# A change to a kernel

A Trainium2 kernel in Tile. Each change is traced through the code before it is run; then its result is given, and at the end why.

## The inputs

From the reference program:

~~~python
D_MODEL = 1024
BATCH = 1
SEQ = 2048
DEPTH = 1
CHUNK = 64
LRU_WIDTH = 512
LRU_HEADS = 8
LRU_HEAD_DIM = LRU_WIDTH // LRU_HEADS
LRU_CONV_WIDTH = 4
LRU_C = 8.0
GMLP_WIDTH = 512
GMLP_GROUPS = 4
GMLP_GROUP_DIM = GMLP_WIDTH // GMLP_GROUPS
GMLP_BLOCK = 128
MIX_WIDTH = LRU_WIDTH + GMLP_WIDTH
IN_COLS = 2 * LRU_WIDTH + 2 * GMLP_WIDTH
D_FF = 3 * D_MODEL
FFN_CONV_WIDTH = 3
N_MOD = 6
EPS = 1e-6
kernel_name = "hybrid_rglru_gmlp_convffn_block"
_first_inputs = setup_inputs
_narrow_inputs = setup_inputs
~~~

The reference program's inputs, by name, type and shape:

~~~text
x: float32 [1, 2048, 1024]
c: float32 [1, 1024]
w_ada: float32 [1, 1024, 6144]
b_ada: float32 [1, 6144]
g_mix_pre: float32 [1, 1024]
g_mix_post: float32 [1, 1024]
w_in: float32 [1, 1024, 2048]
conv_w: float32 [1, 4, 512]
conv_b: float32 [1, 512]
w_rgate: float32 [1, 8, 64, 64]
b_rgate: float32 [1, 8, 64]
w_igate: float32 [1, 8, 64, 64]
b_igate: float32 [1, 8, 64]
lru_a: float32 [1, 512]
v_norm_g: float32 [1, 512]
v_norm_b: float32 [1, 512]
w_spatial: float32 [1, 4, 128, 128]
b_spatial: float32 [1, 4, 128]
g_lru_out: float32 [1, 512]
g_gmlp_out: float32 [1, 512]
w_out: float32 [1, 1024, 1024]
g_ffn_pre: float32 [1, 1024]
g_ffn_post: float32 [1, 1024]
w_up: float32 [1, 1024, 6144]
ffn_conv_w: float32 [1, 3, 6144]
ffn_conv_b: float32 [1, 6144]
w_down: float32 [1, 3072, 1024]
~~~

## The kernel

This version passes the check below. Parts that the changes do not touch are left out, as marked.

~~~python
from contextlib import ExitStack
import numpy as np
import concourse.bass as bass
import concourse.tile as tile
from concourse import mybir
from concourse._compat import with_exitstack
from concourse.masks import make_identity
F32 = mybir.dt.float32
F32R = mybir.dt.float32r
AF = mybir.ActivationFunctionType
ALU = mybir.AluOpType
P = 128
D = 1024
SEQ = 2048
ND = D // P
TC = 512
NC = SEQ // TC
FT = 1024
NFC = SEQ // FT
NF = 24
GROUPS = [(0, 1), (1, 1), (2, 2), (4, 2), (6, 1), (7, 1)]
EPS = 1e-6
_COLS = [("c", 8), ("b_ada", 48), ("g_mix_pre", 8), ("g_mix_post", 8), ("conv_w", 16), ("conv_b", 4),
         ("b_rgate", 4), ("b_igate", 4), ("lru_a", 4), ("g_lru_out", 4), ("g_gmlp_out", 4),
         ("g_ffn_pre", 8), ("g_ffn_post", 8), ("ffn_conv_w", 144), ("ffn_conv_b", 48), ("v_norm_g", 4)]
_OFF = {}
# ... lines 27 to 30 left out
NCOL = _n
@with_exitstack
def block_kernel(ctx: ExitStack, tc: tile.TileContext, xt, cols, rows, wada, wada_r, win_k, win_s, win_v, wgate, wsp, wout, wup, wdown, out):
    nc = tc.nc
    const = ctx.enter_context(tc.tile_pool(name="const", bufs=1))
    tp = hp = ctx.enter_context(tc.tile_pool(name="tp", bufs=36))
    wp = ctx.enter_context(tc.tile_pool(name="wp", bufs=8))
    rw = ctx.enter_context(tc.tile_pool(name="rw", bufs=4))
    lp = ctx.enter_context(tc.tile_pool(name="lp", bufs=3))
    rp = ctx.enter_context(tc.tile_pool(name="rp", bufs=6))
    sp = ctx.enter_context(tc.tile_pool(name="sp", bufs=1))
    mixer_ps = ExitStack()
    ps = mixer_ps.enter_context(tc.tile_pool(name="ps", bufs=4, space=bass.MemoryType.PSUM))
    dram = ctx.enter_context(tc.tile_pool(name="dram", bufs=1, space=bass.MemoryType.DRAM))
    vec, act, pool, pe, sync = nc.vector, nc.scalar, nc.gpsimd, nc.tensor, nc.sync
    def t4(name):
        return tp.tile([P, 2, 512], F32, tag="t4", name=name)
    def y4(name):
        return tp.tile([P, 2, 512], F32R, tag="t4", name=name)
    def h4(name):
        return hp.tile([P, 2, 512], F32R, tag="t4", name=name)
    def psum(name):
        return ps.tile([P, 2, 512], F32, tag="ps", name=name)
    banks = []
    def bank(name):
        return banks[0].tile([P, 512], F32, tag="pf", name=name) if banks else psum(name)[:, 0]
    def bc2(ap):
        return ap.unsqueeze(1).broadcast_to([P, 2, 512])
    def ks(ts, k):
        return ts[k // 2][:, k % 2]
    bg = []
    def tick():
        for g in list(bg):
            try:
                next(g)
            except StopIteration:
                bg.remove(g)
    def drain(*gens):
        for g in gens or list(bg):
            for _ in g:
                pass
            if g in bg:
                bg.remove(g)
    def start(*gens):
        bg.extend(gens)
        return gens
    def wait(n):
        for _ in range(n):
            yield
    prm = const.tile([P, NCOL], F32, name="prm")
    sync.dma_start(out=prm, in_=cols)
    def col(name, j=0):
        o = _OFF[name] + j
        return prm[:, o:o + 1]
    def colr(name, j, n):
        o = _OFF[name] + j
        return prm[:, o:o + n]
    onesf = tp.tile([P, P], F32, tag="t4", name="onesf")
    vec.memset(onesf, 1.0 / D)
    onesD = const.tile([P, P], F32R, name="onesD")
    vec.tensor_copy(out=onesD, in_=onesf)
    ident = const.tile([P, P], F32, name="ident")
    make_identity(nc, ident)
    one = const.tile([P, 1], F32, name="one")
    vec.memset(one, 1.0)
    epst = const.tile([P, 1], F32, name="epst")
    vec.memset(epst, EPS)
    mhalf = const.tile([P, 4], F32, name="mhalf")
    pool.memset(mhalf, -0.5)
    x2d = dram.tile([NFC, P, ND, FT], F32, name="x2d")
    gd = dram.tile([NFC, P, NF, FT], F32, name="gd")
    o2d = dram.tile([2, P, 4, 2, 512], F32, name="o2d")
    def split(hi, lo, src, eng, leng=None):
        if eng == "act":
            act.copy(out=hi, in_=src)
        elif eng == "pool":
            pool.tensor_scalar(out=hi, in0=src, scalar1=1.0, scalar2=0.0, op0=ALU.mult, op1=ALU.add)
        else:
            vec.tensor_copy(out=hi, in_=src)
        (leng or vec).tensor_tensor(out=lo, in0=src, in1=hi.bitcast(F32), op=ALU.subtract)
    def weight(src, shape, name, eng="act", leng=None, mk=None, ahead=200, mkraw=None):
        with tc.high_priority(offset=ahead):
            raw = mkraw(f"{name}_r") if mkraw else rw.tile(shape, F32, tag="wraw", name=f"{name}_r")
            sync.dma_start(out=raw, in_=src)
            if mk is None:
                hi = wp.tile(shape, F32R, tag="w", name=f"{name}_h")
                lo = wp.tile(shape, F32R, tag="w", name=f"{name}_l")
            else:
                hi, lo = mk(shape, f"{name}_h"), mk(shape, f"{name}_l")
            split(hi, lo, raw, eng, leng)
        return hi, lo
    kept = {}
    def weight_once(key, src, shape, name, leng):
        if key in kept:
            with tc.high_priority(offset=200):
                hi = wp.tile(shape, F32R, tag="w", name=f"{name}_h")
                lo = wp.tile(shape, F32R, tag="w", name=f"{name}_l")
# ... lines 128 to 131 left out
        kept[key] = [dram.tile(shape, F32, name=f"kept_{key[0]}{key[1]}_{q}") for q in range(2)]
# ... lines 133 to 135 left out
    def h_like(shape, name):
        return hp.tile(shape, F32R, tag="t4", name=name)
    def mm3(out, w, m, first, last):
        (wh, wl), (mh, ml) = w, m
        pe.matmul(out=out, lhsT=wh, rhs=mh, start=first, stop=False)
        pe.matmul(out=out, lhsT=wh, rhs=ml, start=False, stop=False)
        pe.matmul(out=out, lhsT=wl, rhs=mh, start=False, stop=last)
    def mm3x2(outs, w, ms, first, last):
        (wh, wl) = w
        for o, (mh, ml) in zip(outs, ms):
            pe.matmul(out=o, lhsT=wh, rhs=mh, start=first, stop=False)
            pe.matmul(out=o, lhsT=wh, rhs=ml, start=False, stop=False)
        for o, (mh, ml) in zip(outs, ms):
            pe.matmul(out=o, lhsT=wl, rhs=mh, start=False, stop=last)
    def rms_split(ssum, name, n=512):
        with tc.high_priority(offset=100):
            shl = y4(f"{name}_hl")
            split(shl[:, 0, :n], shl[:, 1, :n], ssum, "dve")
        return shl
    def rms_bcast(shl, scale, name, tag="r2", bufs=2, n=512):
        pt = bank(f"{name}_m")
        for q in range(2):
            pe.matmul(out=pt[:, :n], lhsT=onesD, rhs=shl[:, q, :n], start=(q == 0), stop=(q == 1))
        r = rp.tile([P, 512], F32, tag="r", name=f"{name}_r")
        with tc.high_priority(offset=100):
            act.activation(out=r[:, :n], in_=pt[:, :n], func=AF.Sqrt, scale=scale, bias=epst)
            vec.reciprocal(out=r[:, :n], in_=r[:, :n])
        return r
    class SumSq:
        def __init__(self, name, eng=None):
            self.acc, self.name, self.n, self.eng = None, name, 0, eng or pool
        def add(self, t):
            s = t4(f"{self.name}_s{self.n}")
            self.n += 1
            act.activation(out=s, in_=t, func=AF.Square)
            if self.acc is None:
                self.acc = s
            else:
                self.eng.tensor_tensor(out=self.acc, in0=self.acc, in1=s, op=ALU.add)
        def done(self):
            a = self.acc
            vec.tensor_tensor(out=a[:, 0], in0=a[:, 0], in1=a[:, 1], op=ALU.add)
            return rms_split(a[:, 0], self.name)
    def load_x(src, c, j, name, mk=None):
        x = mk(f"{name}_{j}") if mk else lp.tile([P, 2, 512], F32, tag="ld", name=f"{name}_{j}")
        sync.dma_start(out=x, in_=src[c // 2, :, 2 * j:2 * j + 2, (c % 2) * 512:(c % 2) * 512 + 512])
        return x
    rx = {}
    h = {}
    def x_rms(c, late=2):
        q = SumSq(f"n{c}")
        for j in range(4):
            q.add(load_x(xt, c, j, f"xq{c}"))
            yield
        yield
        hl = q.done()
        yield from wait(late)
        rx[c] = rms_bcast(hl, 1.0, f"n{c}", "rr", 4)
    def build_h(src, c, hl, s, sh, name):
        hi, lo = hl
        r = rx[c]
        for j in range(4):
            x = load_x(src, c, j, name)
            hi.append(h4(f"{name}hi{j}"))
            lo.append(h4(f"{name}lo{j}"))
            for b in range(2):
                d = 2 * j + b
                vec.scalar_tensor_tensor(out=x[:, b], in0=x[:, b], scalar=s[:, d:d + 1], in1=r, op0=ALU.mult, op1=ALU.mult)
                act.activation(out=hi[j][:, b], in_=x[:, b], func=AF.Identity, bias=sh[:, d:d + 1])
            for b in range(2):
                d = 2 * j + b
                vec.scalar_tensor_tensor(out=lo[j][:, b], in0=x[:, b], scalar=sh[:, d:d + 1], in1=hi[j][:, b].bitcast(F32), op0=ALU.add, op1=ALU.subtract)
            yield
    cact = const.tile([P, 8], F32, name="cact")
    act.activation(out=cact, in_=colr("c", 0, 8), func=AF.Silu)
    modc = const.tile([P, 48], F32, name="modc")
    modv = modc.rearrange("p (m k) -> p m k", k=8)
    bav = colr("b_ada", 0, 48).rearrange("p (m k) -> p m k", k=8)
    def ada_task(m, pause=0):
        acc = tp.tile([P, 8, P], F32, tag="t4", name=f"ada_m{m}")
        flat = acc.rearrange("p k c -> p (k c)")
        for kt in range(8):
            w = lp.tile([P, 8 * P], F32, tag="ld", name=f"wada_{m}_{kt}")
            sync.dma_start(out=w, in_=wada_r[m - 2, kt])
            if kt == 0:
                vec.tensor_scalar(out=flat, in0=w, scalar1=cact[:, 0:1], scalar2=None, op0=ALU.mult)
            else:
                vec.scalar_tensor_tensor(out=flat, in0=w, scalar=cact[:, kt:kt + 1], in1=flat, op0=ALU.mult, op1=ALU.add)
            yield from wait(1 + pause)
        yield from wait(5)
        o = modv[:, m]
        for q in range(2):
            pt = bank(f"adaps_m{m}_{q}").rearrange("p (b c) -> p b c", c=P)
            for kb in range(4):
                pe.transpose(out=pt[:, kb], in_=acc[:, 4 * q + kb], identity=ident)
            vec.tensor_reduce(out=o[:, 4 * q:4 * q + 4], in_=pt, axis=mybir.AxisListType.X, op=ALU.add)
        vec.tensor_tensor(out=o, in0=o, in1=bav[:, m], op=ALU.add)
    sm = const.tile([P, 8], F32, name="sm")
    shm = modc[:, 0:8]
    gm = const.tile([P, 8], F32, name="gm")
    sf = const.tile([P, 8], F32, name="sf")
    shf = modc[:, 24:32]
    gf = const.tile([P, 8], F32, name="gf")
    tails = const.tile([P, NC, 4, 3], F32, name="tails")
    hlast = const.tile([P, NC, 4], F32, name="hlast")
    m8sp = const.tile([P, 4], F32, name="m8sp")
    p4sp = const.tile([P, 4], F32, name="p4sp")
    def softplus():
        la = colr("lru_a", 0, 4)
        e1, e2, e3, e4, spl = [const.tile([P, 4], F32, name=f"spt{i}") for i in range(5)]
        vec.scalar_tensor_tensor(out=e1, in0=la, scalar=-1.0, in1=la, op0=ALU.mult, op1=ALU.max)
        act.activation(out=e2, in_=e1, func=AF.Exp, scale=-1.0)
        vec.tensor_scalar(out=e3, in0=e2, scalar1=2.0, scalar2=None, op0=ALU.add)
        vec.reciprocal(out=e3, in_=e3)
        vec.tensor_tensor(out=e2, in0=e2, in1=e3, op=ALU.mult)
        vec.tensor_tensor(out=e3, in0=e2, in1=e2, op=ALU.mult)
        nt = 9
        vec.tensor_scalar(out=e4, in0=e3, scalar1=1.0 / (2 * nt + 1), scalar2=1.0 / (2 * nt - 1), op0=ALU.mult, op1=ALU.add)
        for n in range(nt - 2, -1, -1):
            vec.tensor_tensor(out=e4, in0=e4, in1=e3, op=ALU.mult)
            vec.tensor_scalar(out=e4, in0=e4, scalar1=1.0 / (2 * n + 1), scalar2=None, op0=ALU.add)
        vec.tensor_tensor(out=e4, in0=e4, in1=e2, op=ALU.mult)
        vec.tensor_scalar(out=e1, in0=la, scalar1=-1.0, scalar2=0.0, op0=ALU.mult, op1=ALU.max)
        vec.scalar_tensor_tensor(out=spl, in0=e4, scalar=2.0, in1=e1, op0=ALU.mult, op1=ALU.add)
        vec.tensor_scalar(out=m8sp, in0=spl, scalar1=-8.0, scalar2=None, op0=ALU.mult)
        vec.tensor_scalar(out=p4sp, in0=spl, scalar1=4.0, scalar2=None, op0=ALU.mult)
    cm = {}
    def mixer_consts():
        graw = lp.tile([P, 8, P], F32, tag="ld", name="graw")
        sync.dma_start(out=graw, in_=wgate)
        ghi = tp.tile([P, 8, P], F32R, tag="t4", name="ghi")
        glo = tp.tile([P, 8, P], F32R, tag="t4", name="glo")
        split(ghi, glo, graw, "pool")
        vb = lp.tile([P, 2, 512], F32, tag="ld", name="vb")
        sync.dma_start(out=vb, in_=rows.partition_broadcast(P))
        bw = t4("bw")
        sync.dma_start(out=bw[:, 1], in_=wsp)
        wsT = bw[:, 1].rearrange("p (g i) -> p g i", i=P)
        vec.memset(wsT[64:P, :, 0:64], 0.0)
        pt = psum("bsp")
        for g in range(4):
            pe.matmul(out=pt[:, 0, g * P:(g + 1) * P], lhsT=vb[:, 0, g * P:(g + 1) * P], rhs=wsT[:, g], start=True, stop=True)
        vec.tensor_tensor(out=bw[:, 0], in0=pt[:, 0], in1=vb[:, 1], op=ALU.add)
        cm.update(ghi=ghi, glo=glo, bsp=bw[:, 0], wsT=wsT)
    Y, HU = {}, {}
    last = {}
    def zmm(c, out, w, k):
        hi, lo = h[c]
        mm3(out, (w[0][:, k], w[1][:, k]), (ks(hi, k), ks(lo, k)), k == 0, k == 7)
    def zblock(c, b, out):
        w = weight_once(("s", b), win_s[b], [P, 8, P], f"win{c}_{b}", pool if b % 2 else vec)
        for k in range(8):
            zmm(c, out, w, k)
    def lru_conv(c, blk, pb, ab):
        w = [col("conv_w", t * 4 + blk) for t in range(4)]
        act.activation(out=ab, in_=pb, func=AF.Identity, scale=w[3], bias=col("conv_b", blk))
        for t, s in ((2, 1), (1, 2), (0, 3)):
            vec.scalar_tensor_tensor(out=ab[:, s:], in0=pb[:, :512 - s], scalar=w[t], in1=ab[:, s:], op0=ALU.mult, op1=ALU.add)
        if c < NC - 1:
            vec.tensor_copy(out=tails[:, c, blk], in_=pb[:, 509:512])
        if c > 0:
            tl = tails[:, c - 1, blk]
            for t, s in ((2, 1), (1, 2), (0, 3)):
                vec.scalar_tensor_tensor(out=ab[:, :s], in0=tl[:, 3 - s:], scalar=w[t], in1=ab[:, :s], op0=ALU.mult, op1=ALU.add)
# ... lines 300 to 313 left out
    def lru_scan(c):
        H = HU[c][0]
# ... lines 316 to 335 left out
    def lru_gate_out(c, j, pt):
        g = t4(f"gg{c}_{j}")
        last["gelu"] = act.activation(out=g, in_=pt, func=AF.Gelu_apprx_tanh)
        return g
    def v_proj(c):
# ... lines 341 to 354 left out
        V = []
# ... lines 356 to 360 left out
    def v_norm(c, V):
        st = sp.tile([P, 4, 6], F32, tag="bst", name=f"bst{c}")
        ag = sp.tile([P, 4, 2], F32, tag="bag", name=f"bag{c}")
        rv = sp.tile([P, 4], F32, tag="rv", name=f"rv{c}")
# ... lines 365 to 367 left out
        vec.tensor_scalar(out=rv, in0=ag[:, :, 1], scalar1=EPS, scalar2=None, op0=ALU.add)
        pool.tensor_tensor(out=rv, in0=rv, in1=mhalf, op=ALU.pow)
        nm = sp.tile([P, 4], F32, tag="nm", name=f"nm{c}")
        vec.scalar_tensor_tensor(out=nm, in0=ag[:, :, 0], scalar=-1.0, in1=rv, op0=ALU.mult, op1=ALU.mult)
# ... lines 372 to 389 left out
    def mixer_z(c, first=None):
        gates = []
        if first is None:
            A = []
            for j in range(2):
                pt = psum(f"lx{c}_{j}")
                a = t4(f"xc{c}_{j}")
                for b in range(2):
                    zblock(c, 2 * j + b, pt[:, b])
                    if b:
                        for e in range(2):
                            lru_conv(c, 2 * j + e, pt[:, e], a[:, e])
                    tick()
                A.append(a)
                gates.append(lru_gates(c, j, a))
                next(gates[j])
            G = []
        else:
            A, G = first
            for j in range(2):
                gates.append(lru_gates(c, j, A[j]))
                next(gates[j])
        V = v_proj(c)
        for j in range(len(G), 2):
            pt = psum(f"lg{c}_{j}")
            for b in range(2):
                zblock(c, 4 + 2 * j + b, pt[:, b])
                tick()
            G.append(lru_gate_out(c, j, pt))
        for g in gates:
            for _ in g:
                pass
        with tc.issue_after(last["gate"].ins):
            v_norm(c, V)
        lru_scan(c)
        U = HU[c][1]
        for j in range(2):
            pool.tensor_tensor(out=HU[c][0][j], in0=HU[c][0][j], in1=G[j], op=ALU.mult)
        for j in range(2):
            pt = psum(f"u{c}_{j}")
            for b in range(2):
                zblock(c, 8 + 2 * j + b, pt[:, b])
                tick()
            u = t4(f"uu{c}_{j}")
            act.activation(out=u, in_=pt, func=AF.Gelu_apprx_tanh)
            U.append(u)
        spatial(c, V, U)
    def norm_scale(c, late=2):
        qs = []
        for tiles, name in zip(HU[c], (f"rl{c}", f"rg{c}")):
            qs.append(SumSq(name))
            for t in tiles:
                qs[-1].add(t)
            yield
        hls = [q.done() for q in qs]
        yield from wait(late)
        rs = [rms_bcast(hl, 2.0, f"r{n}{c}") for n, hl in zip("lg", hls)]
        yield
        for tiles, gname, r in zip(HU[c], ("g_lru_out", "g_gmlp_out"), rs):
            for j in range(2):
# ... lines 450 to 452 left out
                yield
    def norm_split(c):
        Y[c] = []
        mk = y4 if c == NC - 1 else h4
        for tiles, name in zip(HU[c], (f"rl{c}", f"rg{c}")):
            for j in range(2):
                yt = mk(f"{name}h{j}"), mk(f"{name}l{j}")
                split(yt[0], yt[1], tiles[j], "act")
                Y[c].append(yt)
                yield
    def mixer_norm(c, late=2):
        yield from norm_scale(c, late)
        yield from norm_split(c)
    def mixer_out(c, late=False):
        Yt = Y[c]
        O = []
        q = SumSq(f"rp{c}")
        for j in range(4):
            pt = psum(f"o{c}_{j}")
            for b in range(2):
                wh, wl = weight_once(("o", 2 * j + b), wout[2 * j + b], [P, 8, P], f"wout{c}_{j}_{b}", pool if b else vec)
                for k in range(8):
                    mm3(pt[:, b], (wh[:, k], wl[:, k]), (Yt[k // 2][0][:, k % 2], Yt[k // 2][1][:, k % 2]), k == 0, k == 7)
                tick()
            o = t4(f"oo{c}_{j}")
            act.copy(out=o, in_=pt)
            q.add(o)
            if late:
                sync.dma_start(out=o2d[c - 2, :, j], in_=o)
            else:
                O.append(o)
        return O, q
    rlate = {}
    def late_rms(c, q):
        hl = q.done()
        yield
        rlate[c] = rms_bcast(hl, 1.0, f"rp{c}")
    def late_post(c):
        r = rlate[c]
        q = SumSq(f"rq{c}")
        for j in range(4):
            x = load_x(xt, c, j, f"xr{c}")
            o = t4(f"ol{c}_{j}")
            sync.dma_start(out=o, in_=o2d[c - 2, :, j])
            for b in range(2):
                vec.scalar_tensor_tensor(out=o[:, b], in0=o[:, b], scalar=gm[:, 2 * j + b:2 * j + b + 1], in1=r, op0=ALU.mult, op1=ALU.mult)
            vec.tensor_tensor(out=o, in0=o, in1=x, op=ALU.add)
            sync.dma_start(out=x2d[c // 2, :, 2 * j:2 * j + 2, (c % 2) * 512:(c % 2) * 512 + 512], in_=o)
            q.add(o)
            yield
        hl = q.done()
        yield
        rq[c] = hl
    rq = {}
    def mixer_post(c, O, q):
        yield
        hl = q.done()
        yield from wait(2)
        r = rms_bcast(hl, 1.0, f"rp{c}")
        q = SumSq(f"rq{c}")
        for j in range(4):
            x = load_x(xt, c, j, f"xr{c}")
            for b in range(2):
                o = O[j][:, b]
                vec.scalar_tensor_tensor(out=o, in0=o, scalar=gm[:, 2 * j + b:2 * j + b + 1], in1=r, op0=ALU.mult, op1=ALU.mult)
            pool.tensor_tensor(out=O[j], in0=O[j], in1=x, op=ALU.add)
            sync.dma_start(out=x2d[c // 2, :, 2 * j:2 * j + 2, (c % 2) * 512:(c % 2) * 512 + 512], in_=O[j])
            q.add(O[j])
            yield
        yield
        hl = q.done()
        yield from wait(6)
        rx[c] = rms_bcast(hl, 1.0, f"rq{c}", "rr", 4)
    def h_task(c, rms=True):
        if rms:
            yield from x_rms(c)
            yield
        h[c] = ([], [])
        yield from build_h(xt, c, h[c], sm, shm, f"x{c}")
    wk, adat, acc0, adap = {}, {}, {}, {}
    def first_ada(kb, n):
        adat[kb] = []
        o = sum(2 * m for k, m in GROUPS if k < kb)
        for q in range(2 * n):
            t = t4(f"ada{kb}_{q}")
            sync.dma_start(out=t, in_=wada[o + q].rearrange("p (a c) -> p a c", a=2))
            t = t.rearrange("p a c -> p (a c)").rearrange("p (t c) -> p t c", c=256 * n)
            adat[kb] += [t[:, i] for i in range(4 // n)]
    def first_acc(kb, n, kts):
        for kt in kts:
            w = adat[kb][kt]
            if kb not in acc0:
                acc0[kb] = t4(f"acc0_{kb}")[:, 0, :256 * n]
                vec.tensor_scalar(out=acc0[kb], in0=w, scalar1=cact[:, kt:kt + 1], scalar2=None, op0=ALU.mult)
            else:
                vec.scalar_tensor_tensor(out=acc0[kb], in0=w, scalar=cact[:, kt:kt + 1], in1=acc0[kb], op0=ALU.mult, op1=ALU.add)
    def first_pe(kb, kts):
        adap[kb] = psum(f"adap{kb}")
        for kt in kts:
            for m in range(2):
                pe.matmul(out=adap[kb][:, m, 0:1], lhsT=adat[kb][kt][:, m * P:(m + 1) * P], rhs=cact[:, kt:kt + 1], start=(kt == kts[0]), stop=False)
        for m in range(2):
            pe.matmul(out=adap[kb][:, m, 0:1], lhsT=acc0[kb][:, m * P:(m + 1) * P], rhs=one, start=False, stop=True)
    def first_tr(kb, n):
        adap[kb] = psum(f"adap{kb}")
        for i in range(2 * n):
            last["tr"] = pe.transpose(out=adap[kb][:, 0, i * P:(i + 1) * P], in_=acc0[kb][:, i * P:(i + 1) * P], identity=ident)
    def first_mod(kb, n, half):
        o, bias = modv[:, 0:2, kb:kb + n], bav[:, 0:2, kb:kb + n]
        if half:
            vec.tensor_tensor(out=o, in0=adap[kb][:, :, 0:1], in1=bias, op=ALU.add)
        else:
            vec.tensor_reduce(out=o, in_=adap[kb][:, 0, 0:256 * n].rearrange("p (m k c) -> p m k c", k=n, c=P), axis=mybir.AxisListType.X, op=ALU.add)
            vec.tensor_tensor(out=o, in0=o, in1=bias, op=ALU.add)
        vec.scalar_tensor_tensor(out=sm[:, kb:kb + n], in0=modc[:, 8 + kb:8 + kb + n], scalar=1.0, in1=colr("g_mix_pre", kb, n), op0=ALU.add, op1=ALU.mult)
    def first_w(kb):
        raw = t4(f"wk{kb}_r").rearrange("p a c -> p (a c)")[:, :6 * P].rearrange("p (b c) -> p b c", c=P)
        sync.dma_start(out=raw, in_=win_k[kb])
        wk[kb] = [raw]
    def first_wsplit(kb):
        w = [wp.tile([P, 8, P], F32R, tag="w", name=f"wk{kb}_{t}")[:, :6] for t in ("whi", "wlo")]
        split(*w, wk[kb][0], "act", pool)
        wk[kb] = w
    def first_xr(kb, eng):
        x = ks(x0, kb)
        eng.tensor_tensor(out=x, in0=x, in1=rx[0], op=ALU.mult)
    def first_h(kb):
        if kb % 2 == 0:
            hi.append(h4(f"x0hi{kb}"))
            lo.append(h4(f"x0lo{kb}"))
        x = ks(x0, kb)
        act.activation(out=x, in_=x, func=AF.Identity, scale=sm[:, kb:kb + 1], bias=shm[:, kb:kb + 1])
        act.copy(out=ks(hi, kb), in_=x)
    def first_lo(kb):
        vec.tensor_tensor(out=ks(lo, kb), in0=ks(x0, kb), in1=ks(hi, kb).bitcast(F32), op=ALU.subtract)
    def first_z(kb, bs):
        for b in bs:
            w = wk[kb]
            mm3(fp[b // 2][:, b % 2], (w[0][:, b], w[1][:, b]), (ks(hi, kb), ks(lo, kb)), kb == 0, kb == 7)
    def first_z_after(kb):
        with tc.issue_after(last["tr"].ins):
            first_z(kb, range(6))
    def ahead(f, *a):
        with tc.high_priority(offset=40):
            f(*a)
# ... lines 598 to 608 left out
    for j, x in enumerate(x0):
        sq.append(hp.tile([P, 2, 512], F32, tag="t4", name=f"n0_s{j}"))
        act.activation(out=sq[j], in_=x, func=AF.Square)
    vec.tensor_tensor(out=sq[1], in0=sq[1], in1=sq[0], op=ALU.add)
    vec.tensor_tensor(out=sq[1], in0=sq[1], in1=sq[2], op=ALU.add)
    vec.tensor_tensor(out=sq[3][:, 0], in0=sq[3][:, 0], in1=sq[3][:, 1], op=ALU.add)
# ... lines 615 to 617 left out
    rx[0] = rp.tile([P, 512], F32, tag="r", name="n0_r")
    act.activation(out=rx[0], in_=n0[:, 0], func=AF.Sqrt, scale=1.0, bias=epst)
    vec.reciprocal(out=rx[0], in_=rx[0])
# ... lines 621 to 646 left out
    ahead(first_tr, 2, 2)
    ahead(first_mod, 2, 2, False)
    first_z_after(1)
    ahead(first_wsplit, 2)
# ... lines 651 to 655 left out
    first_z(2, range(6))
    ahead(first_xr, 4, pool)
    ahead(first_xr, 5, pool)
    ahead(first_lo, 3)
    ahead(first_acc, 4, 2, range(2, 8))
    ahead(first_tr, 4, 2)
    ahead(first_mod, 4, 2, False)
    first_z_after(3)
    ahead(first_wsplit, 4)
# ... lines 665 to 669 left out
    first_z(4, range(6))
    ahead(first_xr, 6, pool)
    ahead(first_xr, 7, pool)
    ahead(first_lo, 5)
    ahead(first_acc, 6, 1, range(3, 8))
    ahead(first_tr, 6, 1)
    ahead(first_mod, 6, 1, False)
    first_z_after(5)
    ahead(first_wsplit, 6)
# ... lines 679 to 682 left out
    ahead(first_tr, 7, 1)
    ahead(first_mod, 7, 1, False)
    first_z_after(6)
    ahead(first_wsplit, 7)
# ... lines 687 to 692 left out
    for j in range(2):
        a = t4(f"xc0_{j}")
        for b in range(2):
            lru_conv(0, 2 * j + b, fp[j][:, b], a[:, b])
        A0.append(a)
    G0 = [lru_gate_out(0, 0, fp[2])]
    ht = start(h_task(1))
    for _ in range(2):
        tick()
    m2, = start(ada_task(2, 2))
    mixer_z(0, (A0, G0))
    drain(*ht)
    for c in range(1, NC):
        nt = start(mixer_norm(0) if c == 1 else norm_split(c - 1))
        xr = start(x_rms(c + 1, 8)) if c + 1 < NC else ()
        mixer_z(c)
        drain(*xr, *nt)
        if c == 1:
            m3, = start(ada_task(3, 1))
        if c == 2:
            m4, = start(ada_task(4, 1))
        if c + 1 < NC:
            ht = start(h_task(c + 1, False), norm_scale(c, 3))
            O, q = mixer_out(c - 1)
            drain(*ht)
            if c == 1:
                drain(m2)
                vec.tensor_tensor(out=gm, in0=modc[:, 16:24], in1=colr("g_mix_post", 0, 8), op=ALU.mult)
            start(mixer_post(c - 1, O, q))
    drain()
    vec.scalar_tensor_tensor(out=sf, in0=modc[:, 32:40], scalar=1.0, in1=colr("g_ffn_pre", 0, 8), op0=ALU.add, op1=ALU.mult)
    H2 = {}
    PLAIN = 2
    hs = dram.tile([NFC, 2, 4, P, 2, 512], F32, name="hs")
    wkd = dram.tile([NF, 7, P, 2, 4, P], F32, name="wkd")
    def put(C, i, o, x):
        hl = h4(f"h{o}_{C}{i}h"), h4(f"h{o}_{C}{i}l")
        split(hl[0], hl[1], x, "act")
        H2.setdefault(C, {}).setdefault(o, [None, None])[i] = hl
    def normed(C, t, j, name):
        x = load_x(x2d, 2 * C + t, j, name)
        for b in range(2):
            d = 2 * j + b
            vec.scalar_tensor_tensor(out=x[:, b], in0=x[:, b], scalar=sf[:, d:d + 1], in1=rx[2 * C + t], op0=ALU.mult, op1=ALU.mult)
            act.activation(out=x[:, b], in_=x[:, b], func=AF.Identity, bias=shf[:, d:d + 1])
        return x
    def h2_plain(C, i):
        for q, (o, t, j) in enumerate((("11", 0, i), ("12", 0, i + 2), ("21", 1, i), ("22", 1, i + 2))):
            x = normed(C, t, j, f"xf{C}{i}{o}")
            put(C, i, o, x)
            act.dma_start(out=hs[C, i, q], in_=x)
            yield
    def h2_sums(C, i, get, plain=()):
        a21 = get(1, i, "21")
        a22 = get(1, i + 2, "22")
        if plain:
            put(C, i, "22", a22)
        yield
        vec.tensor_tensor(out=a22, in0=a22, in1=a21, op=ALU.add)
        put(C, i, "s1", a22)
        yield
        a11 = get(0, i, "11")
        if plain:
            put(C, i, "11", a11)
        yield
        vec.tensor_tensor(out=a22, in0=a22, in1=a11, op=ALU.subtract)
        put(C, i, "s2", a22)
        yield
        vec.tensor_tensor(out=a11, in0=a11, in1=a21, op=ALU.subtract)
        put(C, i, "s3", a11)
        yield
        a12 = get(0, i + 2, "12")
        if plain:
            put(C, i, "12", a12)
        yield
        vec.tensor_tensor(out=a12, in0=a12, in1=a22, op=ALU.subtract)
        put(C, i, "s4", a12)
    def from_store(C, i):
        def get(t, j, o):
            x = lp.tile([P, 2, 512], F32, tag="ld", name=f"hs{C}{i}{o}")
            sync.dma_start(out=x, in_=hs[C, i, ("11", "12", "21", "22").index(o)])
            return x
        return get
    def from_x2(C, i):
        return lambda t, j, o: normed(C, t, j, f"xf{C}{i}{o}")
    ftails = const.tile([P, 2 * NF, 2], F32, name="ftails")
    def f_tile(name):
        return tp.tile([P, FT], F32, tag="t4", name=name)
    def e_tile(name):
        return rp.tile([P, 512], F32, tag="r", name=name)
    def piece(src, name):
        t = wp.tile([P, 2, 4, P], F32R, tag="w", name=name)
        split(t[:, 0], t[:, 1], src, "act")
        return t
    def conv(C, blk, R):
        a = f_tile(f"a{C}_{blk}")
        w = [col("ffn_conv_w", t * 48 + blk) for t in range(3)]
        act.activation(out=a, in_=R, func=AF.Identity, scale=w[2], bias=col("ffn_conv_b", blk))
        for t, s in ((1, 1), (0, 2)):
            vec.scalar_tensor_tensor(out=a[:, s:], in0=R[:, :FT - s], scalar=w[t], in1=a[:, s:], op0=ALU.mult, op1=ALU.add)
        if C == 0:
            act.copy(out=ftails[:, blk], in_=R[:, FT - 2:FT])
        else:
            for t, s in ((1, 1), (0, 2)):
                vec.scalar_tensor_tensor(out=a[:, :s], in0=ftails[:, blk, 2 - s:], scalar=w[t], in1=a[:, :s], op0=ALU.mult, op1=ALU.add)
        return a
    def raw_up(C, f):
        wg, wv = [rw.tile([P, 8, P], F32, tag="wraw", name=f"wu{q}{C}_{f}") for q in "gv"]
        sync.dma_start(out=wg, in_=wup[f])
        sync.dma_start(out=wv, in_=wup[NF + f])
        return wg[:, :4], wg[:, 4:], wv[:, :4], wv[:, 4:]
    PIECES = ("11", "t1", "t2", "21", "22", "t3", "t4")
    def up_weights(C, f):
        n = f"{C}_{f}"
        w = {}
        if C == 1 and f >= PLAIN:
            with tc.high_priority(offset=200):
                for q, k in enumerate(PIECES):
                    if q % 3 == 2:
                        w[k] = rw.tile([P, 2, 4, P], F32R, tag="wraw", name=f"wr{k}_{n}")
                    else:
                        w[k] = wp.tile([P, 2, 4, P], F32R, tag="w", name=f"w{k}_{n}")
                    sync.dma_start(out=w[k].bitcast(F32), in_=wkd[f, q])
            return w
        with tc.high_priority(offset=200):
            b11, b21, b12, b22 = raw_up(C, f)
            t = lp.tile([P, 2, 4, P], F32, tag="ld", name=f"wt{n}")
            t2, t1 = t[:, 0], t[:, 1]
            w["11"] = piece(b11, f"w11_{n}")
            pool.tensor_tensor(out=t1, in0=b12, in1=b11, op=ALU.subtract)
            w["t1"] = piece(t1, f"wt1_{n}")
            pool.tensor_tensor(out=t2, in0=b22, in1=t1, op=ALU.subtract)
            w["t2"] = piece(t2, f"wt2_{n}")
            w["21"] = piece(b21, f"w21_{n}")
            pool.tensor_tensor(out=b12, in0=b22, in1=b12, op=ALU.subtract)
            w["22"] = piece(b22, f"w22_{n}")
            w["t3"] = piece(b12, f"wt3_{n}")
            pool.tensor_tensor(out=t2, in0=b21, in1=t2, op=ALU.subtract)
            w["t4"] = piece(t2, f"wt4_{n}")
        if C == 0:
            for q, k in enumerate(PIECES):
                sync.dma_start(out=wkd[f, q], in_=w[k].bitcast(F32))
        return w
    def prod(C, pt, a, w, first=True, last=True, more=False):
        for k in range(4):
            hi, lo = H2[C][a][k // 2]
            wh, wl, mh, ml = w[:, 0, k], w[:, 1, k], hi[:, k % 2], lo[:, k % 2]
            pe.matmul(out=pt, lhsT=wh, rhs=mh, start=first and not more and k == 0, stop=False, skip_group_check=more)
            pe.matmul(out=pt, lhsT=wh, rhs=ml, start=False, stop=False, skip_group_check=more)
            pe.matmul(out=pt, lhsT=wl, rhs=mh, start=False, stop=last and k == 3, skip_group_check=more)
    def gated(C, f, v, g):
        act.activation(out=g, in_=g, func=AF.Gelu_apprx_tanh)
        vec.tensor_tensor(out=g, in0=g, in1=v, op=ALU.mult)
        sync.dma_start(out=gd[C, :, f], in_=g)
    def up_plain(C, f):
        n = f"{C}_{f}"
        with tc.high_priority(offset=200):
            b11, b21, b12, b22 = raw_up(C, f)
            w = {k: piece(b, f"w{k}_{n}") for k, b in (("12", b12), ("22", b22), ("11", b11), ("21", b21))}
        R = []
        for c in "21":
            r = f_tile(f"R{c}{n}")
            for t in range(2):
                pt = bank(f"up{c}{t}{n}")
                prod(C, pt, f"{t + 1}1", w["1" + c], last=False)
                prod(C, pt, f"{t + 1}2", w["2" + c], first=False)
                act.copy(out=r[:, 512 * t:512 * t + 512], in_=pt)
            R.append(conv(C, NF * (c == "2") + f, r))
            tick()
        gated(C, f, *R)
    def up_pair(C, f):
        n = f"{C}_{f}"
        w = up_weights(C, f)
        pa = bank(f"upa{n}")
        prod(C, pa, "11", w["11"])
        m1 = e_tile(f"m1{n}")
        act.copy(out=m1, in_=pa)
        pc = bank(f"upc{n}")
        prod(C, pc, "s1", w["t1"])
        m5 = e_tile(f"m5{n}")
        act.copy(out=m5, in_=pc)
        yield
        prod(C, pa, "s2", w["t2"], more=True)
        x0 = e_tile(f"x0{n}")
        act.copy(out=x0, in_=pa)
        Rg, Rv = f_tile(f"Rg{n}"), f_tile(f"Rv{n}")
        pb = bank(f"upb{n}")
        prod(C, pb, "12", w["21"])
        vec.tensor_tensor(out=Rg[:, :512], in0=pb, in1=m1, op=ALU.add)
        prod(C, pc, "s4", w["22"], more=True)
        vec.tensor_tensor(out=Rv[:, :512], in0=pc, in1=x0, op=ALU.add)
        prod(C, pa, "s3", w["t3"], more=True)
        vec.tensor_tensor(out=Rv[:, 512:], in0=pa, in1=m5, op=ALU.add)
        v = conv(C, NF + f, Rv)
        yield
        prod(C, pa, "22", w["t4"], more=True)
        act.copy(out=Rg[:, 512:], in_=pa)
        g = conv(C, f, Rg)
        gated(C, f, v, g)
    def up_phase(C, f0, on=lambda f: None):
        before = None
        for f in range(f0, NF):
            on(f)
            g = up_pair(C, f)
            next(g)
            if before:
                drain(before)
            next(g)
            before = g
            tick()
        drain(before)
    done = []
    def down(C, t):
        n = f"{C}{t}"
        sl = slice(512 * t, 512 * t + 512)
        pts = {}
        G, W = {}, {}
        def operands(f):
            if f % 2 == 0:
                with tc.high_priority(offset=150):
                    raw = rw.tile([P, 2, 512], F32, tag="wraw", name=f"gr{n}_{f}")
                    sync.dma_start(out=raw, in_=gd[C, :, f:f + 2, sl])
                    hl = [wp.tile([P, 2, 512], F32R, tag="w", name=f"g{q}{n}_{f}") for q in "hl"]
                    split(hl[0], hl[1], raw, "act")
                for b in range(2):
                    G[f + b] = hl[0][:, b], hl[1][:, b]
            W[f] = weight(wdown[f], [P, 8, P], f"wd{n}_{f}", ahead=150)
        def mm(f, d):
            if d not in pts:
                pts[d] = bank(f"dn{n}_{d}")
            wh, wl = W[f]
            mm3(pts[d], (wh[:, d], wl[:, d]), G[f], f == 0, f == NF - 1)
        O, acc = [], []
        end = C == NFC - 1 and t == 1
        def evict(d):
            if d % 2 == 0:
                O.append(t4(f"fo{n}_{d}"))
            acc.append(e_tile(f"fs{n}_{d}"))
            act.activation(out=acc[-1], in_=pts[d], func=AF.Square)
            o = O[-1][:, d % 2]
            if end and d % 2:
                vec.tensor_copy(out=o, in_=pts[d])
            else:
                act.copy(out=o, in_=pts[d])
            if d:
                vec.tensor_tensor(out=acc[0], in0=acc[0], in1=acc[-1], op=ALU.add)
        for f in range(2):
            operands(f)
            for d in range(7):
                mm(f, d)
            tick()
        while done:
            drain(done.pop(0))
        for f in range(2):
            mm(f, 7)
        for f in range(2, NF - 2):
            operands(f)
            for d in range(8):
                mm(f, d)
            tick()
        for f in range(NF - 2, NF):
            operands(f)
        for d in range(8):
            for f in range(NF - 2, NF):
                mm(f, d)
            evict(d)
            tick()
        hl = rms_split(acc[0], f"fr{n}")
        if end:
            copied = sync.dma_start(out=out[C, :, :, sl], in_=x2d[C, :, :, sl])
        def final():
            r = rms_bcast(hl, 1.0, f"fr{n}")
            yield
            for j in range(4):
                if not end:
                    xr = lp.tile([P, 2, 512], F32, tag="ld", name=f"fx{n}_{j}")
                    sync.dma_start(out=xr, in_=x2d[C, :, 2 * j:2 * j + 2, sl])
                for b in range(2):
                    o = O[j][:, b]
                    vec.scalar_tensor_tensor(out=o, in0=o, scalar=gf[:, 2 * j + b:2 * j + b + 1], in1=r, op0=ALU.mult, op1=ALU.mult)
                if end:
                    add = pool.dma_start(out=out[C, :, 2 * j:2 * j + 2, sl], in_=O[j], accum_op=ALU.add)
                    tc.add_manual_dep(add.ins, copied.ins.name, mybir.DependencyInfo(mybir.DependencyClass.Sync, mybir.DependencyReason.DATA), reason="residual in place")
                    continue
                vec.tensor_tensor(out=O[j], in0=O[j], in1=xr, op=ALU.add)
                sync.dma_start(out=out[C, :, 2 * j:2 * j + 2, sl], in_=O[j])
                yield
        done.append(final())
    def late_chunks():
        yield from late_rms(NC - 1, q3)
        for c in (NC - 2, NC - 1):
            yield
            yield from late_post(c)
            yield
            rx[c] = rms_bcast(rq[c], 1.0, f"rq{c}")
    nt = start(mixer_norm(NC - 1, 2))
    for _ in range(2):
        tick()
    nt += start(h2_plain(0, 0))
    O, q = mixer_out(NC - 2, True)
    drain(*nt)
    lt = start(late_rms(NC - 2, q))
    nt = start(h2_plain(0, 1), h2_sums(0, 0, from_store(0, 0)))
    O, q3 = mixer_out(NC - 1, True)
    drain(*lt, *nt)
    mixer_ps.close()
    banks.append(ctx.enter_context(tc.tile_pool(name="pf", bufs=8, space=bass.MemoryType.PSUM)))
    st = start(h2_sums(0, 1, from_store(0, 1)))
    for f in range(PLAIN):
        for _ in range(2):
            tick()
        up_plain(0, f)
    drain(*st)
    up_phase(0, PLAIN, lambda f: start(late_chunks()) if f == PLAIN + 1 else None)
    drain()
    for t in range(2):
        start(h2_sums(1, t, from_x2(1, t), True), *(() if t else (ada_task(5, 1),)))
        down(0, t)
        drain()
        if t == 0:
            vec.tensor_tensor(out=gf, in0=modc[:, 40:48], in1=colr("g_ffn_post", 0, 8), op=ALU.mult)
    up_phase(1, 0, lambda f: [drain(done.pop(0)) for _ in done[:]] if f == 1 else None)
    for t in range(2):
        down(1, t)
    for g in done:
        drain(g)
_OUTS = [((NFC, P, ND, FT), "float32")]
def _layout(i):
    a = {k: np.asarray(v) for k, v in i.items()}
    x = a["x"][0]
    r = {}
    r["xt"] = x.reshape(NFC, FT, ND, P).transpose(0, 3, 2, 1)
    def cc(v):
        return np.asarray(v).reshape(-1, P).T
    parts = {"c": a["c"][0]}
    for k, _ in _COLS[1:]:
        parts[k] = a[k][0].reshape(-1)
    r["cols"] = np.concatenate([cc(parts[k]) for k, _ in _COLS], axis=1)
    r["rows"] = np.stack([a["v_norm_b"][0], a["b_spatial"][0].reshape(-1)], axis=0)
    w = a["w_ada"][0].reshape(8, P, 6, 8, P)
    first = []
    for kb, n in GROUPS:
        t = w[:, :, 0:2, kb:kb + n].transpose(1, 0, 2, 3, 4).reshape(P, 2 * n, 1024)
        first += [t[:, q] for q in range(2 * n)]
    first = np.stack(first, axis=0)
    rest = w[:, :, 2:].reshape(8, P, 4, D).transpose(2, 0, 1, 3)
    r["wada"] = first
# ... lines 1040 to 1044 left out
    g = np.zeros((2, 4, 2, 64, 2, 64), np.float32)
    for q, k in enumerate(("w_rgate", "w_igate")):
        wg = a[k][0].reshape(4, 2, 64, 64)
        for s in range(2):
# ... lines 1049 to 1052 left out
    r["wup"] = a["w_up"][0].reshape(8, P, 48, P).transpose(2, 1, 0, 3)
    r["wdown"] = a["w_down"][0].reshape(NF, P, ND, P)
    return {k: np.ascontiguousarray(v) for k, v in r.items()}
_ARGS = ["xt", "cols", "rows", "wada", "wada_r", "win_k", "win_s", "win_v", "wgate", "wsp", "wout", "wup", "wdown"]
def kernel(**inputs):
    import concourse.bacc as _bacc
    import concourse.tile as _tile
    from concourse import mybir as _mybir
    from concourse.bass_utils import run_bass_kernel_spmd as _run
    nc = _bacc.Bacc("TRN2", target_bir_lowering=False, num_devices=1, dynamic_dma_scratch_size=2048)
    lay = _layout(inputs)
    arrays, args = {}, []
    for name in _ARGS:
        a = lay[name]
        arrays[f"in_{name}_dram"] = a
        args.append(nc.dram_tensor(f"in_{name}_dram", a.shape, _mybir.dt.from_np(a.dtype), kind="ExternalInput").ap())
    for i, (shape, dtype) in enumerate(_OUTS):
        dt = _mybir.dt.from_np(np.dtype(dtype))
        args.append(nc.dram_tensor(f"out_{i}_dram", shape, dt, kind="ExternalOutput").ap())
    with _tile.TileContext(nc, schedule_with_timeline_sim=True) as tc:
        block_kernel(tc, *args)
    r = _run(nc, [arrays], core_ids=[0])
# ... lines 1075 to 1077 left out
~~~

## The check

Each version is built for the chip and then run in the instruction-level simulator with its race detector on. The run must end, and the outputs must be finite and agree with the reference within bounds. A version can fail by a data race, a semaphore race, a deadlock, NaN or inf, wrong values, a read of memory that it has not written, or a refusal by the build. The simulator fills memory that was never written with NaN and refuses most reads of bytes that still belong to an earlier tile. Tile gives a tile its slot at its first write; tiles of one tag take their slots in the order in which the code first writes them, while other ready work may be reordered; a deadlock over slots is found when the kernel is built.

## Change 1, to the kernel above

~~~diff
--- before.py
+++ after.py
@@ -224,11 +224,15 @@
             yield from wait(1 + pause)
         yield from wait(5)
         o = modv[:, m]
-        for q in range(2):
-            pt = bank(f"adaps_m{m}_{q}").rearrange("p (b c) -> p b c", c=P)
-            for kb in range(4):
-                pe.transpose(out=pt[:, kb], in_=acc[:, 4 * q + kb], identity=ident)
-            vec.tensor_reduce(out=o[:, 4 * q:4 * q + 4], in_=pt, axis=mybir.AxisListType.X, op=ALU.add)
+        if banks:
+            pts = [bank(f"adaps_m{m}_{q}").rearrange("p (b c) -> p b c", c=P) for q in range(2)]
+        else:
+            pts = [psum(f"adaps_m{m}").rearrange("p q (b c) -> p (q b) c", c=P)]
+        n = 8 // len(pts)
+        for kb in range(8):
+            pe.transpose(out=pts[kb // n][:, kb % n], in_=acc[:, kb], identity=ident)
+        for q, pt in enumerate(pts):
+            vec.tensor_reduce(out=o[:, n * q:n * q + n], in_=pt, axis=mybir.AxisListType.X, op=ALU.add)
         vec.tensor_tensor(out=o, in0=o, in1=bav[:, m], op=ALU.add)
     sm = const.tile([P, 8], F32, name="sm")
     shm = modc[:, 0:8]
@@ -475,7 +479,8 @@
                     mm3(pt[:, b], (wh[:, k], wl[:, k]), (Yt[k // 2][0][:, k % 2], Yt[k // 2][1][:, k % 2]), k == 0, k == 7)
                 tick()
             o = t4(f"oo{c}_{j}")
-            act.copy(out=o, in_=pt)
+            with tc.high_priority(offset=60 if late else 0):
+                act.copy(out=o, in_=pt)
             q.add(o)
             if late:
                 sync.dma_start(out=o2d[c - 2, :, j], in_=o)
@@ -703,7 +708,7 @@
     mixer_z(0, (A0, G0))
     drain(*ht)
     for c in range(1, NC):
-        nt = start(mixer_norm(0) if c == 1 else norm_split(c - 1))
+        nt = start(mixer_norm(0, 4) if c == 1 else norm_split(c - 1))
         xr = start(x_rms(c + 1, 8)) if c + 1 < NC else ()
         mixer_z(c)
         drain(*xr, *nt)
@@ -747,29 +752,33 @@
         a22 = get(1, i + 2, "22")
         if plain:
             put(C, i, "22", a22)
+        else:
+            a11 = get(0, i, "11")
+            a12 = get(0, i + 2, "12", True)
         yield
         vec.tensor_tensor(out=a22, in0=a22, in1=a21, op=ALU.add)
         put(C, i, "s1", a22)
         yield
-        a11 = get(0, i, "11")
         if plain:
+            a11 = get(0, i, "11")
             put(C, i, "11", a11)
-        yield
+            yield
         vec.tensor_tensor(out=a22, in0=a22, in1=a11, op=ALU.subtract)
         put(C, i, "s2", a22)
         yield
         vec.tensor_tensor(out=a11, in0=a11, in1=a21, op=ALU.subtract)
         put(C, i, "s3", a11)
         yield
-        a12 = get(0, i + 2, "12")
         if plain:
+            a12 = get(0, i + 2, "12")
             put(C, i, "12", a12)
-        yield
+            yield
         vec.tensor_tensor(out=a12, in0=a12, in1=a22, op=ALU.subtract)
         put(C, i, "s4", a12)
     def from_store(C, i):
-        def get(t, j, o):
-            x = lp.tile([P, 2, 512], F32, tag="ld", name=f"hs{C}{i}{o}")
+        def get(t, j, o, other=False):
+            n = f"hs{C}{i}{o}"
+            x = t4(n) if other else lp.tile([P, 2, 512], F32, tag="ld", name=n)
             sync.dma_start(out=x, in_=hs[C, i, ("11", "12", "21", "22").index(o)])
             return x
         return get
@@ -816,19 +825,17 @@
             return w
         with tc.high_priority(offset=200):
             b11, b21, b12, b22 = raw_up(C, f)
-            t = lp.tile([P, 2, 4, P], F32, tag="ld", name=f"wt{n}")
-            t2, t1 = t[:, 0], t[:, 1]
             w["11"] = piece(b11, f"w11_{n}")
-            pool.tensor_tensor(out=t1, in0=b12, in1=b11, op=ALU.subtract)
-            w["t1"] = piece(t1, f"wt1_{n}")
-            pool.tensor_tensor(out=t2, in0=b22, in1=t1, op=ALU.subtract)
-            w["t2"] = piece(t2, f"wt2_{n}")
+            pool.tensor_tensor(out=b11, in0=b12, in1=b11, op=ALU.subtract)
+            w["t1"] = piece(b11, f"wt1_{n}")
+            pool.tensor_tensor(out=b12, in0=b22, in1=b12, op=ALU.subtract)
             w["21"] = piece(b21, f"w21_{n}")
-            pool.tensor_tensor(out=b12, in0=b22, in1=b12, op=ALU.subtract)
+            pool.tensor_tensor(out=b11, in0=b22, in1=b11, op=ALU.subtract)
+            w["t2"] = piece(b11, f"wt2_{n}")
             w["22"] = piece(b22, f"w22_{n}")
             w["t3"] = piece(b12, f"wt3_{n}")
-            pool.tensor_tensor(out=t2, in0=b21, in1=t2, op=ALU.subtract)
-            w["t4"] = piece(t2, f"wt4_{n}")
+            pool.tensor_tensor(out=b21, in0=b21, in1=b11, op=ALU.subtract)
+            w["t4"] = piece(b21, f"wt4_{n}")
         if C == 0:
             for q, k in enumerate(PIECES):
                 sync.dma_start(out=wkd[f, q], in_=w[k].bitcast(F32))
@@ -902,28 +909,34 @@
             tick()
         drain(before)
     done = []
+    od = dram.tile([P, ND, 512], F32, name="od")
     def down(C, t):
         n = f"{C}{t}"
         sl = slice(512 * t, 512 * t + 512)
         pts = {}
         G, W = {}, {}
+        end = C == NFC - 1 and t == 1
+        by_dram = C == 0 and t == 1
+        last_f = 4 if end else 2
         def operands(f):
             if f % 2 == 0:
                 with tc.high_priority(offset=150):
                     raw = rw.tile([P, 2, 512], F32, tag="wraw", name=f"gr{n}_{f}")
                     sync.dma_start(out=raw, in_=gd[C, :, f:f + 2, sl])
-                    hl = [wp.tile([P, 2, 512], F32R, tag="w", name=f"g{q}{n}_{f}") for q in "hl"]
+                    if f >= NF - last_f and end:
+                        hl = [h4(f"g{q}{n}_{f}") for q in "hl"]
+                    else:
+                        hl = [wp.tile([P, 2, 512], F32R, tag="w", name=f"g{q}{n}_{f}") for q in "hl"]
                     split(hl[0], hl[1], raw, "act")
                 for b in range(2):
                     G[f + b] = hl[0][:, b], hl[1][:, b]
-            W[f] = weight(wdown[f], [P, 8, P], f"wd{n}_{f}", ahead=150)
+            W[f] = weight(wdown[f], [P, 8, P], f"wd{n}_{f}", ahead=150, mk=h_like if f >= NF - last_f and end else None)
         def mm(f, d):
             if d not in pts:
                 pts[d] = bank(f"dn{n}_{d}")
             wh, wl = W[f]
             mm3(pts[d], (wh[:, d], wl[:, d]), G[f], f == 0, f == NF - 1)
         O, acc = [], []
-        end = C == NFC - 1 and t == 1
         def evict(d):
             if d % 2 == 0:
                 O.append(t4(f"fo{n}_{d}"))
@@ -936,6 +949,8 @@
                 act.copy(out=o, in_=pts[d])
             if d:
                 vec.tensor_tensor(out=acc[0], in0=acc[0], in1=acc[-1], op=ALU.add)
+            if by_dram and d % 2:
+                sync.dma_start(out=od[:, d - 1:d + 1], in_=O[-1])
         for f in range(2):
             operands(f)
             for d in range(7):
@@ -945,32 +960,41 @@
             drain(done.pop(0))
         for f in range(2):
             mm(f, 7)
-        for f in range(2, NF - 2):
+        for f in range(2, NF - last_f):
             operands(f)
             for d in range(8):
                 mm(f, d)
             tick()
-        for f in range(NF - 2, NF):
+        for f in range(NF - last_f, NF):
             operands(f)
         for d in range(8):
-            for f in range(NF - 2, NF):
+            for f in range(NF - last_f, NF):
                 mm(f, d)
             evict(d)
             tick()
         hl = rms_split(acc[0], f"fr{n}")
         if end:
-            copied = sync.dma_start(out=out[C, :, :, sl], in_=x2d[C, :, :, sl])
+            copied = sync.dma_start(out=out[C, :, :4, sl], in_=x2d[C, :, :4, sl])
+            X = []
+            for j in range(2):
+                X.append(t4(f"fx{n}_{j}"))
+                sync.dma_start(out=X[j], in_=x2d[C, :, 4 + 2 * j:6 + 2 * j, sl])
         def final():
             r = rms_bcast(hl, 1.0, f"fr{n}")
             yield
             for j in range(4):
-                if not end:
+                if by_dram:
+                    O[j] = t4(f"fo{n}_{j}")
+                    sync.dma_start(out=O[j], in_=od[:, 2 * j:2 * j + 2])
+                if end and j > 1:
+                    xr = X[j - 2]
+                elif not end:
                     xr = lp.tile([P, 2, 512], F32, tag="ld", name=f"fx{n}_{j}")
                     sync.dma_start(out=xr, in_=x2d[C, :, 2 * j:2 * j + 2, sl])
                 for b in range(2):
                     o = O[j][:, b]
                     vec.scalar_tensor_tensor(out=o, in0=o, scalar=gf[:, 2 * j + b:2 * j + b + 1], in1=r, op0=ALU.mult, op1=ALU.mult)
-                if end:
+                if end and j < 2:
                     add = pool.dma_start(out=out[C, :, 2 * j:2 * j + 2, sl], in_=O[j], accum_op=ALU.add)
                     tc.add_manual_dep(add.ins, copied.ins.name, mybir.DependencyInfo(mybir.DependencyClass.Sync, mybir.DependencyReason.DATA), reason="residual in place")
                     continue
@@ -1011,7 +1035,8 @@
         drain()
         if t == 0:
             vec.tensor_tensor(out=gf, in0=modc[:, 40:48], in1=colr("g_ffn_post", 0, 8), op=ALU.mult)
-    up_phase(1, 0, lambda f: [drain(done.pop(0)) for _ in done[:]] if f == 1 else None)
+    up_phase(1, 0, lambda f: start(done.pop(0)) if f == 3 else None)
+    drain()
     for t in range(2):
         down(1, t)
     for g in done:
~~~

### Trace

1. Hunks in order.
- H1 `ada_task`: eight transposes into one two-bank "ps" tile (or two "pf" banks), then the reduces.
- H2 `mixer_out`: priority of the PSUM copy.
- H3 `mixer_norm(0, 4)`: two more ticks before `rms_bcast`; tags "t4", "r", "ps".
- H4 `h2_sums`, `from_store`: `a11` ("ld") and `a12` ("t4") loaded early when not plain.
- H5 `up_weights`: scratch `t` removed, differences formed in the raw "wraw" tiles.
- H6 `down`: new DRAM tile `od`; `last_f` = 4 at the end; last operands move to "t4"; half residual copy plus `X`.
- H7 `final` of down(0,1) started at f == 3 as a background task; `drain()` added.

2. H1. With `banks` empty (m = 2, 3, 4): one tile [P,2,512] viewed as [P,8,128], n = 8. Block kb starts at kb·512 B, so kb 0–3 lie in bank 0 and kb 4–7 in bank 1; no transpose crosses a bank. The Trainium skill, "PSUM — Partial Sum Buffer", states that a first matmul clears bits and not data, so packed transposes keep each other's output. The reduce reads 1024 fp32 over two banks; the Trainium skill, "Advanced Engine Details and Errata", says trn2 may read several banks in one instruction. For m = 5: n = 4, `pts[0]` takes kb 0–3, `pts[1]` kb 4–7. During `down(0, 0)`, are two "pf" banks free? The task runs 8×2 + 5 = 21 yields and transposes at tick 22. Ticks 1–2 are f = 0, 1, and ticks 3–22 are f = 2..21. At tick 22 all eight `pts[d]` are written and not yet evicted, so 8 of 8 "pf" slots are held.

3. That count seems to conflict with the passing code, which also calls `bank` at tick 22. There, too, the tile waits for a slot freed by `evict(0)`, whose matmuls come later in program order. No later "pf" tile is written before that eviction, and other ready work may be reordered, so nothing cycles. Now `pts[0]` and `pts[1]` need at most two freed banks, though both reduces are written after all transposes. `evict(0)` and `evict(1)` supply them and depend on nothing in `ada_task`. `evict` takes "t4" and "r" slots; `acc` holds one "t4" slot as before. Closed.

4. H2 only changes priority. H3 holds the `hls` tiles and `HU[0]` two ticks longer in "t4" (36 slots). The live count depends on `lru_gates`, `v_proj` and `spatial`, which are left out; no total can be formed.

5. H4, plain path (`from_x2`, three arguments): order a21, a22, put, s1, a11, put, s2, s3, a12, put, s4, identical to before including yields. The four-argument call occurs only with `from_store`, which accepts `other`. Non-plain: "ld" has 3 slots and gets a21, a22, a11 at once; `a12` goes to "t4". Old code also held a21, a22, a11 together until s3. Who else uses "ld" alongside? `h2_plain(0, 1)` runs in the same ticks: tick 1 writes its x, then a21, a22, a11 need three slots. That x is released after `put` and the `hs` store, both issued already. Tick 2's x waits for a free "ld" slot, which arrives after s3 (tick 4), when a21 and a11 are last read.

6. Does s3 depend on that waiting x? The chain s1, s2, s3 needs "t4" tiles from `put`, first written in code order. Tick 2: `h2_plain` calls `put(0,1,"12")`, writing h4 tiles from its x, before `h2_sums` calls `put "s1"`. So "t4" order is h12_01h, h12_01l, then hs1_00h. h12_01h is written from x "12" of tick 2, which needs an "ld" slot.

7. Slots at that point: tick-1 x took slot A, a21 slot B, a22 slot C, a11 takes A once tick-1 x is released. In "ld" order the tick-2 x comes after a11, so all three slots are held by a21, a22, a11. Which can release first?
- a22: written by the s1 add, read by `put s1`, and last read at s4.
- a21: read by the s1 add and by `out=a11, in0=a11, in1=a21` (s3 subtract).
- a11: read by the s2 subtract, overwritten at s3, read by `put s3`.

8. The s3 subtract overwrites a11, so it follows `out=a22, in0=a22, in1=a11` (s2 subtract). That one overwrites a22, so it follows the reads of a22 in `put(C, i, "s1", a22)`. That split first-writes hs1_00h in "t4", which must follow h12_01h, which needs the tick-2 x, which needs a release of a21, a22 or a11. Every release passes through `put s1`. The cycle closes.

9. Are the two generators really interleaved? `nt = start(h2_plain(0, 1), h2_sums(0, 0, from_store(0, 0)))` appends both after `late_rms`; `mixer_out(NC - 1, True)` ticks eight times, and `tick` advances `bg` in list order. Tick 1: plain q=0 to its yield; sums to its first yield, with a21, a22, a11, a12 loaded. Tick 2: plain q=1 (`load_x` into "ld", `put "12"`, h4 tagged "t4"), then sums s1. The order of step 6 holds, since `hp` is `tp` and both use tag "t4".

10. Why did the old code avoid this? Tick 1 held only a21, a22; tick-2 x used the third slot; tick 3: plain x (q=2), then a11; tick 4: plain x (q=3) needs a slot while a21, a22, a11 are held, and its `put "22"` precedes `put s2`. Old release of a21: the s2 subtract needs only `put s1` (tick 2, done) and a11; the s3 subtract then needs only that, and frees a21 without any new "t4" write. No cycle there. The new order differs exactly in that `put s1` stands behind a blocked load. The passing code is consistent with the rule and the new code is not.

11. H5 arithmetic: w11 = b11; b11 ← b12−b11 = t1; b12 ← b22−b12 (t3), after t1 read old b12; b11 ← b22−t1 = t2; b21 ← b21−t2 = t4 after `w["21"]` was split. Values match the old ones; Pool operands are SBUF.

12. H6: `od[:, d-1:d+1]` written at d = 1, 3, 5, 7 covers 0..7, read back in `final` at 2j..2j+2. At the end, `copied` covers blocks 0–3 for j = 0, 1 with accumulate; j = 2, 3 use `X[0]` (blocks 4–5), `X[1]` (6–7) and plain stores. f = 20..23 take 4 G tiles and 8 W tiles in "t4"; `start` at f = 0 and `stop` at f = 23 unchanged. `done` holds one generator at f == 3, since down(0,1) drained the first; `hl` stays live until then, and the ticks of f == 3 to 8 finish it before the new `drain()`.

13. Weighing. H1, H5, H6 and H7 close on printed lines; H3 stays uncounted. The "ld"/"t4" cycle of steps 6–8 follows from printed code order alone and holds on every schedule. It should be found as a slot deadlock when the kernel is built, before any simulation.

Verdict before the run: it deadlocks (chance of passing: 12 in 100).

### Result

The version deadlocked.

~~~text
DeadlockException: Deadlock detected!
Tile xf0112_3_4530 (needed by I-4531, InstDMACopy from kernel.py::181) is waiting for a slot of tag 'ld' of pool 'lp' (bufs=3); all of that tag's slots are held by hs0011_4492, hs0021_4488, hs0022_4490.
Tile w11_0_2_5083 (needed by I-5084, InstTensorCopy from kernel.py::105) is waiting for a slot of tag 'w' of pool 'wp' (bufs=8); all of that tag's slots are held by w11_0_0_4804, w11_0_1_4954, w12_0_0_4798, w12_0_1_4948, w21_0_0_4807, w21_0_1_4957, w22_0_0_4801, w22_0_1_4951.
Tile wug0_4_5358 (needed by I-5360, InstDMACopy from kernel.py::810) is waiting for a slot of tag 'wraw' of pool 'rw' (bufs=4); all of that tag's slots are held by wug0_2_5079, wug0_3_5206, wuv0_2_5080, wuv0_3_5207.
If the tiles on a line above must be live at the same time, raise bufs= for their tag or give some of them another tag.
  line 1097, in kernel: with _tile.TileContext(nc, schedule_with_timeline_sim=True) as tc:
~~~

## Trying a fix

Steps 5 to 8 found it: the `ld` line names xf0112_3 as the tick-2 load, with hs0021, hs0022 and hs0011 holding all three slots. The `w` and `wraw` waits appear to follow. The fault is the early `a11`; `a12` uses `t4` and can stay early.

~~~diff
--- before.py
+++ after.py
@@ -754,5 +754,4 @@
             put(C, i, "22", a22)
         else:
-            a11 = get(0, i, "11")
             a12 = get(0, i + 2, "12", True)
         yield
@@ -760,6 +759,6 @@
         put(C, i, "s1", a22)
         yield
+        a11 = get(0, i, "11")
         if plain:
-            a11 = get(0, i, "11")
             put(C, i, "11", a11)
             yield
~~~

The tick-2 and tick-3 loads share the third `ld` slot before `a11` takes it at tick 3. The tick-4 load waits only for the s3 subtract, which needs `put "s1"` and no later `t4` tile. Early `a12` adds one `t4` slot: 24 H2 tiles, 8 of Y, `a12` and the sum of squares give 34 of 36 before transients. The main risk is a later fault that the build had not reached. Chance of passing: 84 in 100.

The patched version passed the check.

The run confirms that moving the `a11` load back behind `put(C, i, "s1", a22)` ends the deadlock; the patched version was not run on a chip. It cures the fault. It gives up the early `a11` load and keeps the early `a12` in "t4". The pass shows that "t4" suffices, but does not prove the forecast's total of 34, and it tested no hunk alone. No other printed place needs mending.

## Why change 1 failed

The check's description gives the deciding rule: tiles of one tag are first written in code order, so a blocked load also holds back every "t4" tile that the code writes after the one fed by it. Before the change, `a11` was loaded only after `put(C, i, "s1", a22)`. When the tick-4 load then found "ld" full, the s2 and s3 subtracts could free `a21` without a new "t4" write.

On a chip. The build stops while the instructions are being ordered, so no program exists and nothing reaches a chip.

The trace in hindsight. Steps 6 to 8 decided it, and the run bears them out. The "t4" edge in steps 6 and 8 rests on the stated tag-order rule, not on the message. Step 4 met left-out lines (`lru_gates`, `v_proj`, `spatial`) and formed no "t4" total. The patched version keeps that hunk, the early `a12` in "t4", and the `ada_task`, `up_weights` and `down` edits, so the build and the simulator accept them together. The trace named no second fault, and the run showed none.

To carry over. When a load is hoisted in a generator that interleaves with another on a small pool tag, list the holders tick by tick. Whenever the tag is full, check that some holder's release does not wait, through data or through the first-write order of any tag, for anything that itself waits for the blocked load.
